# A change to a kernel

A Trainium2 kernel in raw Bass. Each change is traced through the code before it is run; then its result is given, and at the end why.

## The inputs

From the reference program:

~~~python
D_MODEL = 1024
BATCH = 1
SEQ = 256
DEPTH = 1
DEC_BATCH = 8
DEC_SEQ = 4
PAST_LEN = 2048
PAGE_SIZE = 128
LRU_WIDTH = D_MODEL
LRU_HEADS = 16
LRU_HEAD_DIM = LRU_WIDTH // LRU_HEADS
CONV_WIDTH = 4
LRU_C = 8.0
POOL_WIDTH = D_MODEL
POOL_WINDOWS = (2, 4, 8, 16)
POOL_GROUPS = len(POOL_WINDOWS)
POOL_GROUP_DIM = POOL_WIDTH // POOL_GROUPS
POOL_BUF = max(POOL_WINDOWS) - 1
N_EXPERTS = 32
TOP_K = 4
D_EXPERT = D_MODEL
SWIGLU_LIMIT = 7.0
SWIGLU_ALPHA = 1.702
PLE_DIM = 256
EPS = 1e-6
IN_COLS = LRU_WIDTH + POOL_WIDTH + 2 * D_MODEL
kernel_name = "hybrid_rglru_pool_moe_decode_step"
~~~

The reference program's inputs, by name, type and shape:

~~~text
x_prompt: float32 [1, 256, 1024]
x_sample: float32 [8, 4, 1024]
p_prompt: float32 [1, 1, 256, 256]
p_sample: float32 [1, 8, 4, 256]
state_lru_h: float32 [1, 8, 1024]
state_conv: float32 [1, 8, 3, 1024]
state_pool: float32 [1, 8, 15, 1024]
g_mix: float32 [1, 1024]
w_in: float32 [1, 1024, 4096]
conv_w: float32 [1, 4, 1024]
conv_b: float32 [1, 1024]
w_rg_a: float32 [1, 16, 64, 64]
b_rg_a: float32 [1, 1024]
w_rg_x: float32 [1, 16, 64, 64]
b_rg_x: float32 [1, 1024]
lru_lambda: float32 [1, 1024]
pool_w: float32 [1, 4, 256, 256]
pool_scale: float32 [1, 1024]
w_proj_a: float32 [1, 1024, 1024]
w_proj_b: float32 [1, 1024, 1024]
w_out: float32 [1, 1024, 1024]
g_moe: float32 [1, 1024]
w_router: float32 [1, 1024, 32]
b_router: float32 [1, 32]
w_gate_up: float32 [1, 32, 1024, 2048]
b_gate_up: float32 [1, 32, 2048]
w_down: float32 [1, 32, 1024, 1024]
b_down: float32 [1, 32, 1024]
g_ple: float32 [1, 1024]
w_ple_gate: float32 [1, 1024, 1024]
w_ple: float32 [1, 256, 1024]
g_ple_post: float32 [1, 1024]
g_final: float32 [1024]
~~~

## The kernel

This version passes the check below. Parts that the changes do not touch are left out, as marked.

~~~python
from contextlib import ExitStack
import concourse.bass as bass
from concourse import mybir
ALU = mybir.AluOpType
ACT = mybir.ActivationFunctionType
AX = mybir.AxisListType
F32 = mybir.dt.float32
BF16 = mybir.dt.bfloat16
I32 = mybir.dt.int32
U32 = mybir.dt.uint32
P = 128
D = 1024
KC = D // P
SEQ = 256
DB, DS = 8, 4
NTOK = SEQ + DB * DS
TT = 3
ROWS = [128, 128, 32]
TAIL = 48
CONV = 4
PB = 15
PG = 4
WIN = [2, 4, 8, 16]
HIST = DB * (PB + 1 + CONV - 1)
PLE = 256
EPS = 1e-6
NE = 32
TOPK = 4
CAP = 64
PASSES = -(-NTOK // CAP)
NCH = NE * PASSES
LIMIT, ALPHA = 7.0, 1.702
XA_W = (CONV - 1) + SEQ + DB * (CONV - 1 + DS)
XC_W = XA_W - (CONV - 1)
XB_W = PB + SEQ + DB * (PB + DS)
SLOTS = 6
FRONT = [("in", 0, 0), ("in", 2, 1), ("in", 1, 2), ("in", 3, 3), ("in", 4, 4), ("in", 5, 5),
         ("in", 6, 0), ("in", 7, 1), ("b", 0, 2), ("b", 1, 3), ("a", 0, 4), ("a", 1, 5),
         ("out", 0, 0), ("out", 1, 1)]
MOE_SLOT = [2, 3, 4, 5, 0, 1]
CHUNK_BANK = {"gate": 0, "hT": 0, "xT": 1, "up": 1, "x": 2, "out": 2}
B_S, B_Y = 3, [4, 5, 6]
PAIRS = NE // 2
GATE_LOADS, SMALL_LOADS = 4, 3
GU_PIECES, PIECES = KC // 2, KC // 2 + 2
BIAS_PARTS = 3
BIAS_ROWS = BIAS_PARTS * NE
V_GMIX, V_CW, V_CB, V_BRA, V_BRX, V_LAM, V_PS, V_GMOE, V_GPLE = 0, 8, 40, 48, 56, 64, 72, 80, 88
NVEC = 96
def front_pieces():
    uses, turn = [0] * SLOTS, {}
    for w, j, s in FRONT:
        turn[(w, j)] = (s, uses[s])
        uses[s] += 1
    return turn
def z_order():
    out = []
    for p in range(4):
        out += [2 * p, 2 * p + 1, 8 + 2 * p, 9 + 2 * p]
    return out + list(range(16, 32))
def plan_psum():
    turns, uses = {}, [0] * 8
    ring, at = [0, 1, 2, 7], [0]
    def take(name, bank=None):
        if bank is None:
            bank = ring[at[0] % 4]
            at[0] += 1
        turns[name] = (bank, uses[bank])
        uses[bank] += 1
    take("vec")
    for c in range(KC):
        take(("uT", c))
    order = z_order()
    for n, c in enumerate(order):
        take(("z", c))
        if n == 0:
            for i in range(3):
                take(("hist", i), 4 + i)
        if n % 4 == 3 and n < 16:
            for i in range(4):
                take(("gate", n // 4, i), 3 + i)
# ... lines 82 to 108 left out
def plan_tail():
    names = []
    for kind in ("x2T", "pg"):
        names += [(kind, t, h) for t in range(TT) for h in range(2)]
    return {name: (n % 8, n // 8) for n, name in enumerate(names)}
def chunk_turn(kind, n):
    turn = {"gate": 0, "hT": 1, "xT": 0, "up": 1, "x": -1, "out": 2}[kind]
    return CHUNK_BANK[kind], (max(0, 2 * n + turn) if isinstance(n, int) else n * 2 + turn)
def last_product(w, j):
    if w == "in":
        return ("z", [c for c in z_order() if c // 4 == j][-1])
    return ("out", j, TT - 1) if w == "out" else (w, 4 * j + 3)
def hybrid_layer(nc, x_prompt, x_sample, p_prompt, p_sample, state_lru_h, state_conv, state_pool,
# ... lines 122 to 126 left out
    turns, bank_uses = plan_psum()
    ctx = ExitStack()
    with ctx:
        def sb(name, shape, dt=F32):
            return ctx.enter_context(nc.sbuf_tensor(name, shape, dt))
        def sem(name):
            return ctx.enter_context(nc.semaphore(name))
        ps = ctx.enter_context(nc.psum_tensor("ps", [P, 8, 512], F32))
        ring = sb("ring", [P, SLOTS, KC, 512])
        x_tok = sb("x_tok", [P, TT, D])
        u_tok = sb("u_tok", [P, TT, D])
        work = sb("work", [P, 5, KC * NTOK])
        uT, ya, yb, ga, gb = (work[:, i, :].rearrange("p (c t) -> p c t", c=KC) for i in range(5))
        ident = sb("ident", [P, P])
        before = sb("before", [P, P], BF16)
# ... lines 142 to 149 left out
        vec = sb("vec", [P, NVEC])
# ... lines 151 to 157 left out
        tail_b = sb("tail_b", [P, KC, TAIL])
        xa = sb("xa", [P, 2, 2 * XA_W])
        mixed = sb("mixed", [P, 2, NTOK])
        inv_count = sb("inv_count", [P, PB])
        stat = sb("stat", [P, 5, 4, TT])
        root_spare = sb("root_spare", [P, TT])
# ... lines 164 to 181 left out
        xb, s1, s2 = (flat_x[:, k * 2 * XB_W:(k + 1) * 2 * XB_W].rearrange("p (c w) -> p c w", c=2)
                      for k in range(3))
        raw_hist = work[:, 3, 0:D]
        raw_conv = work[:, 3, D:2 * D]
        raw_vec = work[:, 4, 0:P]
        flat_w = work[:].rearrange("p a b -> p (a b)")
        state_z = flat_w[:, 0:2 * D].rearrange("p (i d) -> p i d", i=2)
        at = KC * NTOK
        bias = flat_w[:, at:at + 3 * D]
        at += 3 * D
        state_h = flat_w[:, at:at + D]
        bias_parts = flat_w[:, at:at + 3 * D // 2].bitcast(BF16)
        at += 3 * D // 2
        g_last = flat_w[:, at:at + D]
        ple = flat_w[:, 5 * KC * NTOK - TT * D:5 * KC * NTOK].rearrange("p (t d) -> p t d", t=TT)
        g_post = gate_x[:].rearrange("p c w -> p (c w)")
        p_tok = gate_a[:].rearrange("p c w -> p (c w)")[:, 0:TT * PLE].rearrange("p (t c) -> p t c", t=TT)
        wple = poolw[:].rearrange("p a b c -> p (a b c)").rearrange("p (k c) -> p k c", k=2)
        pT = mixed
        square_row = xa[:].rearrange("p a b -> p (a b)")[:, 0:D]
        xg = flat_w[:, 0:KC * CAP].rearrange("p (c s) -> p c s", c=KC)
        gate = flat_w[:, 512:1024]
        up = flat_w[:, 1024:1536]
        sg = flat_w[:, 1536:2048]
        sel = flat_w[:, 2048:2048 + TT * CAP].rearrange("p (t s) -> p t s", s=CAP)
        hT = gate_a[:].rearrange("p c w -> p (c w)")[:, 0:KC * CAP].rearrange("p (c s) -> p c s", s=CAP)
        x_rows = gate_a[:].rearrange("p c w -> p (c w)")[:, 512:1024]
        used = poolw[:].rearrange("p a b c -> p (a b c)")
        o_pair = used[:, 0:D]
# ... lines 211 to 221 left out
        landed = [sem(f"ring_landed{s}") for s in range(SLOTS)]
        filled = [sem(f"psum_filled{b}") for b in range(8)]
        emptied = [sem(f"psum_emptied{b}") for b in range(8)]
        x_landed = [sem(f"x_landed{t}") for t in range(TT)]
        piece_landed = [sem(f"piece_landed{q}") for q in range(PIECES)]
        piece_used_up = [sem(f"piece_used_up{q}") for q in range(PIECES)]
        vec_landed = [sem(f"vec_landed{i}") for i in range(2)]
        hist_landed = sem("hist_landed")
        gates_landed = sem("gates_landed")
        small_landed = sem("small_landed")
        consts_set = sem("consts_set")
        gates_zeroed = sem("gates_zeroed")
        lam_abs = sem("lam_abs")
        lam_exp = sem("lam_exp")
        u_ready = sem("u_ready")
        xc_ready = sem("xc_ready")
        decay_ready = sem("decay_ready")
        square_ready = sem("square_ready")
        mult_ready = sem("mult_ready")
        h_scanned = sem("h_scanned")
        ya_ready = sem("ya_ready")
        mixed_ready = sem("mixed_ready")
        merged_ready = sem("merged_ready")
        x_back = sem("x_back")
# ... lines 246 to 271 left out
        dve_step = sem("dve_step")
        act_step = sem("act_step")
        pool_step = sem("pool_step")
        squares = [sem(f"squares{g}") for g in range(5)]
# ... lines 276 to 278 left out
        stat_set = sem("stat_set")
        pads_set = sem("pads_set")
        x3_ready = sem("x3_ready")
        wts_raw = sem("wts_raw")
        def tok(t):
            return slice(t * P, t * P + ROWS[t])
        def prompt_samples(buf, pad):
            return buf[:, pad:pad + SEQ], \
                buf[:, pad + SEQ:pad + SEQ + DB * (pad + DS)].rearrange("p (b w) -> p b w", b=DB)
        def quarter(q):
            rows = ring[:, MOE_SLOT[q // 2], :, :].rearrange("p a b -> p (a b)").rearrange("p (k c) -> p k c", k=4)
            return rows[:, 2 * (q % 2):2 * (q % 2) + 2, :]
        def whole_piece(q):
            return ring[:, MOE_SLOT[q], :, :].rearrange("p a b -> p (a b)")
        def column_half(name):
            t, half = (name[2], name[1]) if name[0] == "out" else (name[1], name[2])
            at = ROWS[t] * half if t == TT - 1 else 0
            return slice(at, at + ROWS[t])
        def wait_filled(eng, name):
            bank, turn = turns[name]
            eng.wait_ge(filled[bank], turn + 1)
            return bank
        def wait_read(eng, name):
            bank, turn = turns[name]
            eng.wait_ge(emptied[bank], turn + 1)
        def begin_chunk(eng, kind, n):
            bank, turn = chunk_turn(kind, n)
            eng.wait_ge(emptied[bank], turn + bank_uses[bank])
            return bank
        def chunk_filled(eng, kind, n):
            bank, turn = chunk_turn(kind, n)
            eng.wait_ge(filled[bank], turn + (bank_uses[bank] + 1))
            return bank
        def chunk_read(eng, kind, n):
            bank, turn = chunk_turn(kind, n)
            eng.wait_ge(emptied[bank], turn + (bank_uses[bank] + 1))
        def pair_bank(i):
            return B_Y[i % 3], i // 3
        tail_turns = plan_tail()
        def wait_tail_filled(eng, name):
            bank, turn = tail_turns[name]
            eng.wait_ge(t_filled[bank], turn + 1)
            return bank
        def wait_tail_read(eng, name):
            bank, turn = tail_turns[name]
            eng.wait_ge(t_emptied[bank], turn + 1)
        class Chain:
            def __init__(self, eng, s):
                self.eng, self.s, self.n = eng, s, 0
            def __call__(self, ins):
                ins.then_inc(self.s, 1)
                self.n += 1
                return self.n
            def need(self, n):
                self.eng.wait_ge(self.s, n)
            def link(self, ins):
                self.need(self(ins))
        FRONT_IN = {"in": w_in[0], "a": w_proj_a[0], "b": w_proj_b[0], "out": w_out[0]}
        vectors = [(V_GMIX, g_mix), (V_CW, conv_w), (V_CB, conv_b), (V_BRA, b_rg_a), (V_BRX, b_rg_x),
                   (V_LAM, lru_lambda), (V_PS, pool_scale), (V_GMOE, g_moe), (V_GPLE, g_ple)]
        shares = [vectors[:5], vectors[5:]]
        def load_vectors(eng, part):
            for at, v in shares[part]:
                rows = v.rearrange("a (c p) -> (a c) p", p=P) if v is not conv_w \
                    else v.rearrange("a k (c p) -> (a k c) p", p=P)
                eng.dma_start(raw_vec[at:at + rows.shape[0], :], rows).then_inc(vec_landed[part], 16)
        block = ctx.enter_context(nc.Block())
        @block.sync
        def _(sp):
            def piece(dst_slot, src):
                return sp.dma_start(ring[:, dst_slot, :, :], src.rearrange("(k p) c -> p k c", p=P))
            def front_piece_used(w, j):
                bank, turn = turns[last_product(w, j)]
                sp.wait_ge(filled[bank], turn + 1)
            for t in range(2):
                sp.dma_start(x_tok[:, t, :], x_prompt[0, P * t:P * t + P, :]).then_inc(x_landed[t], 16)
            sp.dma_start(x_tok[0:32, 2, :], x_sample.rearrange("b t d -> (b t) d")).then_inc(x_landed[2], 16)
            sp.wait_ge(gates_zeroed, 2)
            for dst, w in ((gate_a, w_rg_a), (gate_x, w_rg_x)):
                heads = w[0].rearrange("(c q) i j -> q i c j", q=2)
                for q in range(2):
                    sp.dma_start(dst[64 * q:64 * q + 64, :, 64 * q:64 * q + 64], heads[q]).then_inc(gates_landed, 16)
            for i in range(2):
                sp.wait_ge(vec_landed[i], 16 * len(shares[i]))
            holder = {}
            for w, j, s in FRONT:
                if (w, j) == ("in", 1):
                    sp.wait_ge(hist_landed, 16 * 3)
                    sp.dma_start(poolw[:], pool_w[0].rearrange("g (k p) c -> p g k c", p=P)).then_inc(small_landed, 16)
                    sp.dma_start(wrouter[:], w_router[0].rearrange("(k p) e -> p k e", p=P)).then_inc(small_landed, 16)
                    sp.dma_start(brouter[:], b_router[0:1, :].partition_broadcast(P)).then_inc(small_landed, 16)
                if s in holder:
                    front_piece_used(*holder[s])
                piece(s, FRONT_IN[w][:, 512 * j:512 * j + 512]).then_inc(landed[s], 16)
                holder[s] = (w, j)
            gu_rows = w_gate_up[0].rearrange("e k c -> (e k) c")
            dn_rows = w_down[0].rearrange("e k c -> (e k) c")
            def piece_used(q, n):
                if q == GU_PIECES - 1 or q == PIECES - 1:
                    chunk_filled(sp, "up" if q < GU_PIECES else "out", n - 1)
                else:
                    sp.wait_ge(piece_used_up[q], n)
            def expert_piece(q, e):
                if q < GU_PIECES:
                    src = gu_rows[bass.ds(e * D + 2 * P * q, 2 * P), :].rearrange("(p k) c -> p (k c)", k=2)
                else:
                    src = dn_rows[bass.ds(e * D + 4 * P * (q - GU_PIECES), 4 * P), :] \
                        .rearrange("(p k) c -> p (k c)", k=4)
                sp.dma_start(whole_piece(q), src).then_inc(piece_landed[q], 16)
            for q in range(PIECES):
                front_piece_used(*holder[MOE_SLOT[q]])
                expert_piece(q, 0)
            with sp.Fori(1, NE) as e:
                for q in range(PIECES):
                    piece_used(q, e)
                    expert_piece(q, e)
            sp.wait_ge(passes_ready, 1)
            passes = sp.value_load(passes_i[0:1, 0:1], min_val=1, max_val=PASSES)
            with sp.If(passes > 1):
# ... lines 398 to 406 left out
            for t in range(TT):
                sp.wait_ge(y_ready, t + 1)
                dst = y_prompt[0, P * t:P * t + P, :] if t < 2 else y_sample.rearrange("b t d -> (b t) d")
                sp.dma_start(dst, y_tok[0:ROWS[t], t, :]).then_inc(y_stored, 16)
            sp.wait_ge(y_stored, 16 * TT)
        @block.gpsimd
        def _(pool):
            nc.gpsimd.memset(ident[:], 0.0).then_inc(pool_step, 1)
            nc.gpsimd.memset(before[:], 1.0).then_inc(pool_step, 1)
            pool.wait_ge(pool_step, 2)
            nc.gpsimd.affine_select(out=ident[:], in_=ident[:], compare_op=ALU.not_equal, fill=1.0, base=0,
                                    pattern=[[-1, P]], channel_multiplier=1).then_inc(consts_set, 1)
            nc.gpsimd.affine_select(out=before[:], in_=before[:], compare_op=ALU.is_gt, fill=0.0, base=0,
                                    pattern=[[1, P]], channel_multiplier=-1).then_inc(consts_set, 1)
            nc.gpsimd.memset(ones[:], 1.0).then_inc(consts_set, 1)
            nc.gpsimd.iota(iota_cap[:], pattern=[[1, CAP]], base=0, channel_multiplier=0,
# ... lines 423 to 458 left out
            for dst, src in stores:
                pool.dma_start(dst, src).then_inc(state_stored, 16)
            pool.wait_ge(state_stored, 16 * (len(stores) + 1))
            wait_filled(pool, ("a", KC - 1))
            for i in range(BIAS_PARTS):
# ... lines 464 to 474 left out
        def _(pe):
            def begin(name):
                bank, turn = turns[name]
                if turn:
                    pe.wait_ge(emptied[bank], turn)
                return bank
            def turn_block(bank, col, src, rows, width=P):
                return pe.transpose(ps[0:width, bank, col:col + rows], src, ident[0:rows, 0:rows])
            def product(name, pairs, out, ready=None):
                b = begin(name)
                for k, (lhs, rhs) in enumerate(pairs):
                    if ready is not None:
                        pe.wait_ge(ready, k + 1)
                    mm = pe.matmul(out(b), lhs, rhs, start=(k == 0), stop=(k == len(pairs) - 1))
                mm.then_inc(filled[b], 1)
            def wait_piece(w, j):
                s, turn = piece_turn[(w, j)]
                pe.wait_ge(landed[s], 16 * (turn + 1))
                return s
            def channel_block(name, s, c, rhs):
                col = (c % 4) * P
                product(name, [(ring[:, s, k, col:col + P], rhs[:, k, :]) for k in range(KC)],
                        lambda b: ps[:, b, 0:NTOK])
            def column_products(kind, t, rows, weights):
                names = [("out", h, t) if kind == "out" else (kind, t, h) for h in range(2)]
                if t < TT - 1:
                    for name, w in zip(names, weights):
                        product(name, list(zip(rows, w)), lambda b: ps[0:ROWS[t], b, :],
                                merged_ready if name == ("out", 0, 0) else None)
                    return
                banks = [begin(name) for name in names]
                for k, row in enumerate(rows):
                    for name, w, b in zip(names, weights, banks):
                        mm = pe.matmul(ps[column_half(name), b, :], row, w[k], start=(k == 0),
                                       stop=(k == len(rows) - 1))
                        if k == len(rows) - 1:
                            mm.then_inc(filled[b], 1)
            pe.wait_ge(consts_set, 5)
            for i in range(2):
                pe.wait_ge(vec_landed[i], 16 * len(shares[i]))
            b = begin("vec")
            turn_block(b, 0, raw_vec[0:NVEC, :], NVEC).then_inc(filled[b], 1)
            pe.wait_ge(u_ready, TT)
            for c in range(KC):
                b = begin(("uT", c))
                for t in range(TT):
                    mm = turn_block(b, t * P, u_tok[0:ROWS[t], t, c * P:c * P + P], ROWS[t])
                mm.then_inc(filled[b], 1)
            def turn_histories():
                pe.wait_ge(hist_landed, 16 * 3)
                for i in range(3):
                    b = begin(("hist", i))
                    for c in range(3 * i, min(3 * i + 3, KC)):
                        turn_block(b, (c % 3) * HIST, raw_hist[:, c * P:c * P + P], P)
                        mm = turn_block(b, (c % 3) * HIST + P, raw_conv[0:24, c * P:c * P + P], 24)
                    mm.then_inc(filled[b], 1)
            wait_read(pe, ("uT", KC - 2))
            wait_read(pe, ("uT", KC - 1))
            seen = set()
            for n, c in enumerate(z_order()):
                s, _ = piece_turn[("in", c // 4)]
                if c // 4 not in seen:
                    wait_piece("in", c // 4)
                    seen.add(c // 4)
                channel_block(("z", c), s, c, uT)
                if n == 0:
                    turn_histories()
                if n % 4 == 3 and n < 16:
                    p = n // 4
                    if p == 0:
                        pe.wait_ge(gates_landed, 16 * GATE_LOADS)
                    pe.wait_ge(xc_ready, p + 1)
                    for i in range(4):
                        w = gate_a if i < 2 else gate_x
                        product(("gate", p, i), [(w[:, 2 * p + i % 2, :], xc[:, i % 2, :])],
                                lambda b: ps[:, b, 0:XC_W])
# ... lines 551 to 560 left out
            def turn_state(i, src):
                for h in range(2):
                    b = begin(("state", i, h))
                    for c in range(4):
                        mm = turn_block(b, c * P, src[:, 4 * h + c, :], P, TAIL)
                    mm.then_inc(filled[b], 1)
            turn_state(0, tail_a)
            turn_state(1, tail_b)
# ... lines 569 to 575 left out
            for t in range(TT):
                b = begin(("pT", t))
                for k in range(2):
                    mm = turn_block(b, k * P, p_tok[0:ROWS[t], t, k * P:k * P + P], ROWS[t])
                mm.then_inc(filled[b], 1)
            for c in range(KC):
                s = wait_piece("a", c // 4)
                channel_block(("a", c), s, c, ya)
            slots = [wait_piece("out", half) for half in range(2)]
            def turn_residual(t):
                for h in range(2):
                    wait_read(pe, ("out", h, t))
                for h in range(2):
                    b = begin(("xT", t, h))
                    for c in range(4):
                        mm = turn_block(b, c * P, x_tok[0:ROWS[t], t, (4 * h + c) * P:(4 * h + c) * P + P], ROWS[t])
                    mm.then_inc(filled[b], 1)
            def router_logits(t):
                for h in range(2):
                    wait_read(pe, ("xT", t, h))
                M = min(ROWS[t], 64)
                for r in range(0, ROWS[t], M):
                    for k in range(KC):
                        mm = pe.matmul(ps[r:r + M, b, t * NE:t * NE + NE], uT[:, k, t * P + r:t * P + r + M],
                                       wrouter[:, k, :], start=(k == 0), stop=(k == KC - 1))
                return mm
# ... lines 602 to 614 left out
            def embed(t, halves):
                if t == TT - 1:
                    column_products("ple", t, [pT[:, k, tok(t)] for k in range(2)],
                                    [[wple[:, k, 512 * h:512 * h + 512] for k in range(2)] for h in range(2)])
                    return
                for h in halves:
                    product(("ple", t, h), [(pT[:, k, tok(t)], wple[:, k, 512 * h:512 * h + 512]) for k in range(2)],
                            lambda b: ps[0:ROWS[t], b, :])
# ... lines 623 to 633 left out
            def half(g):
                return slice(g * CAP, g * CAP + CAP)
            def gather(n):
                pe.wait_ge(sel_ready, n + 1)
                b = begin_chunk(pe, "x", n)
                for t in range(TT):
                    for g in range(2):
                        mm = pe.matmul(ps[half(g), b, :], sel[:, t, :], x_tok[:, t, 512 * g:512 * g + 512],
                                       start=(t == 0), stop=(t == TT - 1))
                mm.then_inc(filled[b], 1)
            def turn_rows(kind, n, blocks):
                b = begin_chunk(pe, kind, n)
                for j, block in enumerate(blocks):
                    mm = pe.transpose(ps[:, b, j * P:j * P + P], block, ident[:])
                mm.then_inc(filled[b], 1)
# ... lines 649 to 652 left out
            def begin_sums(kind, n, pick, at):
                b = begin_chunk(pe, kind, n)
                for g in range(2):
                    pe.matmul(ps[half(g), b, :], pick[0:BIAS_ROWS, :],
                              bias_parts[0:BIAS_ROWS, at + 512 * g:at + 512 * g + 512],
                              start=True, stop=False)
# ... lines 659 to 697 left out
            with pe.Fori(0, passes) as c:
                with pe.Fori(0, PAIRS) as e2:
# ... lines 700 to 724 left out
                    for t in range(TT):
# ... lines 726 to 728 left out
                        for h in range(2):
                            bank, turn = pair_bank(2 * t + h)
                            pe.matmul(ps[column_half(("y", t, h)), bank, :], sel_wT[:, t, 0:ROWS[t]],
                                      o_pair[:, 512 * h:512 * h + 512], start=True, stop=True).then_inc(filled[bank], 1)
            def begin_tail(name):
                bank, turn = tail_turns[name]
                if turn:
                    pe.wait_ge(t_emptied[bank], turn)
                return bank
# ... lines 738 to 746 left out
            def gate_rows(k, h):
                return quarter(k // 2)[:, k % 2, 512 * h:512 * h + 512]
# ... lines 749 to 765 left out
                            mm.then_inc(t_filled[b], 1)
        @block.scalar
        def _(act):
            step = Chain(act, act_step)
            load_vectors(act, 0)
            def square_sums(g, t, src, scratch):
                nc.scalar.activation(scratch[0:ROWS[t], :], src, ACT.Square,
                                     accum_out=stat[0:ROWS[t], g, 0, t:t + 1]).then_inc(squares[g], 1)
            act.wait_ge(stat_set, 1)
            for t in range(TT):
                act.wait_ge(x_landed[t], 16)
                if t:
                    act.wait_ge(squares[0], t)
                square_sums(0, t, x_tok[0:ROWS[t], t, :], work[:, 0, 0:D])
            act.wait_ge(means[0], 1)
            nc.scalar.activation(stat[:, 0, 2, :], stat[:, 0, 1, :], ACT.Sqrt).then_inc(roots[0], 1)
            act.wait_ge(lam_abs, 1)
            nc.scalar.activation(lam[:, 2, :], lam[:, 1, :], ACT.Exp, scale=-1.0).then_inc(lam_exp, 1)
            def z_block(name, buf, pad, hist, tail_buf):
                b = wait_filled(act, name)
                main, samples = prompt_samples(buf, pad)
                nc.scalar.copy(main, ps[:, b, 0:SEQ])
                nc.scalar.copy(samples[:, :, pad:], ps[:, b, SEQ:NTOK].rearrange("p (b t) -> p b t", b=DB))
                nc.scalar.copy(samples[:, :, 0:pad], hist.rearrange("p (b t) -> p b t", b=DB))
                nc.scalar.copy(tail_buf, ps[:, b, NTOK - TAIL:NTOK]).then_inc(emptied[b], 1)
            def z_lru(p, i):
                c = 2 * p + i
                z_block(("z", c), xa[:, p % 2, i * XA_W:(i + 1) * XA_W], CONV - 1, hist_conv[:, c, :],
                        tail_a[:, c, :])
            def z_pool(p, i):
                c = 2 * p + i
                act.wait_ge(mixed_ready, p) if p else act.wait_ge(pads_set, 1)
                z_block(("z", 8 + c), xb[:, i, :], PB, hist_pool[:, c, :], tail_b[:, c, :])
            def lru_gates(p):
                if p:
                    act.wait_ge(h_scanned, p)
                for i in range(4):
# ... lines 803 to 805 left out
                    nc.scalar.activation(dst[:, i % 2, :], ps[:, b, 0:XC_W], ACT.Sigmoid,
                                         bias=vec[:, bias + c:bias + c + 1]).then_inc(emptied[b], 1)
                if p == 0:
                    act.wait_ge(lam_set, 1)
# ... lines 810 to 817 left out
            def lru_mult(p):
                act.wait_ge(square_ready, p + 1)
                nc.scalar.activation(r_.rearrange("p c w -> p (c w)"), xa[:, p % 2, 0:2 * XC_W], ACT.Sqrt) \
                    .then_inc(mult_ready, 1)
            def lru_out(p):
                act.wait_ge(h_scanned, p + 1)
                for i in range(2):
                    nc.scalar.copy(ya[:, 2 * p + i, 0:SEQ], xc[:, i, 0:SEQ])
                    last = nc.scalar.copy(ya[:, 2 * p + i, SEQ:NTOK].rearrange("p (b t) -> p b t", b=DB),
                                          xc[:, i, SEQ:XC_W].rearrange("p (b w) -> p b w", b=DB)[:, :, CONV - 1:])
                last.then_inc(ya_ready, 1)
            def pool_out(g):
                for e in range(2):
                    b = wait_filled(act, ("pool", g, e))
                    c = 2 * g + e
                    nc.scalar.activation(yb[:, c, :], ps[:, b, 0:NTOK], ACT.Identity,
                                         scale=vec[:, V_PS + c:V_PS + c + 1]).then_inc(emptied[b], 1)
            def z_gate(c):
                b = wait_filled(act, ("z", c))
                dst = ga[:, c - 16, :] if c < 24 else gb[:, c - 24, :]
                nc.scalar.activation(dst, ps[:, b, 0:NTOK], ACT.Sigmoid).then_inc(emptied[b], 1)
            for i in range(3):
                wait_read(act, ("hist", i))
# ... lines 841 to 887 left out
            def embedded(t, h):
                b = wait_filled(act, ("ple", t, h))
                nc.scalar.copy(ple[0:ROWS[t], t, 512 * h:512 * h + 512], ps[column_half(("ple", t, h)), b, :]) \
                    .then_inc(emptied[b], 1)
            for t, h in ((0, 0), (0, 1), (2, 0), (2, 1), (1, 0)):
                embedded(t, h)
            def copy_inputs(n):
                b = chunk_filled(act, "x", n)
                nc.scalar.copy(x_rows, ps[:, b, :]).then_inc(emptied[b], 1)
# ... lines 897 to 904 left out
            act.wait_ge(means[2], 1)
            nc.scalar.activation(stat[:, 2, 2, :], stat[:, 2, 1, :], ACT.Sqrt).then_inc(roots[2], 1)
            act.wait_ge(squares[1], TT)
            for t in range(TT):
                nc.scalar.copy(x2[0:ROWS[t], t, :], x_tok[0:ROWS[t], t, :]).then_inc(x1_copied, 1)
            act.wait_ge(passes_ready, 1)
            passes = act.value_load(passes_i[0:1, 0:1], min_val=1, max_val=PASSES)
            with act.Fori(0, passes) as c:
                with act.Fori(0, PAIRS) as e2:
                    m = c * PAIRS + e2
                    for i in range(2):
# ... lines 916 to 919 left out
                        if i == 1:
                            act.wait_ge(filled[B_S], m + (bank_uses[B_S] + 1))
                            nc.scalar.copy(sel_wT.rearrange("p t s -> p (t s)"), ps[:, B_S, 0:TT * P]) \
                                .then_inc(emptied[B_S], 1)
                        b = chunk_filled(act, "out", n)
                        rows = o_pair[CAP * i:CAP * i + CAP, :]
                        nc.scalar.copy(rows[:, 0:512], ps[0:CAP, b, :])
                        nc.scalar.copy(rows[:, 512:1024], ps[CAP:2 * CAP, b, :]).then_inc(emptied[b], 1)
            for t in range(TT):
                for i in range(2 * TT):
# ... lines 930 to 932 left out
                if t:
                    act.wait_ge(squares[3], t)
                square_sums(3, t, x2[0:ROWS[t], t, :], square_tail)
            act.wait_ge(means[3], 1)
            nc.scalar.activation(stat[:, 3, 2, :], stat[:, 3, 1, :], ACT.Sqrt).then_inc(roots[3], 1)
            act.wait_ge(x2_squared, 1)
            for t in range(TT):
                R = ROWS[t]
                if t:
                    act.wait_ge(x3_ready, t)
                for half in range(2):
                    b = wait_tail_filled(act, ("pg", t, half))
                    nc.scalar.activation(sig[0:R, half, :], ps[column_half(("pg", t, half)), b, :], ACT.Sigmoid,
                                         scale=stat[0:R, 3, 3, t:t + 1]).then_inc(t_emptied[b], 1)
                nc.scalar.activation(root_spare[0:R, t:t + 1], stat[0:R, 3, 3, t:t + 1], ACT.Sqrt)
                act.wait_ge(x3_ready, t + 1)
                square_sums(4, t, x2[0:R, t, :], square_tail)
                act.wait_ge(means[4], t + 1)
                nc.scalar.activation(stat[0:R, 4, 2, t:t + 1], stat[0:R, 4, 1, t:t + 1], ACT.Sqrt) \
                    .then_inc(roots[4], 1)
                if t < TT - 1:
                    nc.scalar.activation(sig_spare[0:R, t:t + 1], stat[0:R, 3, 3, t:t + 1], ACT.Sigmoid)
        @block.vector
        def _(dve):
            step = Chain(dve, dve_step)
            V = nc.vector
            V.memset(stat[:], 1.0).then_inc(stat_set, 1)
            V.memset(gate_a[:], 0.0).then_inc(gates_zeroed, 1)
            V.memset(gate_x[:], 0.0).then_inc(gates_zeroed, 1)
            V.memset(topf[:], -1.0)
            V.memset(wts[:], 1.0)
            for k in range(PB):
                V.memset(inv_count[:, k:k + 1], 1.0 / (k + 1))
            step.link(V.memset(xa[:].rearrange("p b (c w) -> p (b c) w", c=2)[:, :, 0:CONV - 1], 0.0))
            def mean(g, rows, cols):
                V.tensor_scalar(stat[0:rows, g, 1, cols], stat[0:rows, g, 0, cols], 1.0 / D, EPS,
                                ALU.mult, ALU.add).then_inc(means[g], 1)
            dve.wait_ge(squares[0], TT)
            mean(0, P, slice(0, TT))
            dve.wait_ge(roots[0], 1)
            step.link(V.reciprocal(stat[:, 0, 3, :], stat[:, 0, 2, :]))
            for t in range(TT):
                V.tensor_scalar(u_tok[0:ROWS[t], t, :], x_tok[0:ROWS[t], t, :], stat[0:ROWS[t], 0, 3, t:t + 1], None,
                                ALU.mult).then_inc(u_ready, 1)
            dve.wait_ge(u_ready, TT)
            V.memset(xb[:, :, 0:PB], 0.0).then_inc(pads_set, 1)
            b = wait_filled(dve, "vec")
            V.tensor_copy(vec[:], ps[:, b, 0:NVEC]).then_inc(emptied[b], 1)
            wait_read(dve, "vec")
            for c in range(KC):
                b = wait_filled(dve, ("uT", c))
                V.tensor_scalar(uT[:, c, :], ps[:, b, 0:NTOK], vec[:, V_GMIX + c:V_GMIX + c + 1], None,
                                ALU.mult).then_inc(emptied[b], 1)
            for i in range(BIAS_PARTS):
                rows = slice(NE * i, NE * i + NE)
                V.tensor_copy(expert_col[rows, 0:NE], ident[rows, rows])
                V.tensor_copy(expert_col[rows, NE:NE + 1], ident[rows, NE * i:NE * i + 1])
            for c in range(3):
                b = wait_filled(dve, ("hist", c))
                V.tensor_copy(hist[:, 3 * c:min(3 * c + 3, KC), :],
                              ps[:, b, 0:(min(3 * c + 3, KC) - 3 * c) * HIST].rearrange("p (c w) -> p c w", w=HIST)) \
                    .then_inc(emptied[b], 1)
            lm = vec[:, V_LAM:V_LAM + KC]
            L = [lam[:, k, :] for k in range(12)]
# ... lines 997 to 1010 left out
            V.tensor_scalar(L[6], L[11], -8.0, None, ALU.mult)
            V.tensor_scalar(L[7], L[11], 8.0, None, ALU.mult).then_inc(lam_set, 1)
            def conv(p):
                for i in range(2):
# ... lines 1015 to 1101 left out
            def turned(dst, bank, t, at):
                return V.tensor_tensor(dst, ps[:, bank, :].rearrange("p (c t) -> p c t", c=4)[:, :, 0:ROWS[t]],
                                       vec[:, at:at + 4].unsqueeze(2).to_broadcast([P, 4, ROWS[t]]), ALU.mult)
            def inverse_root(g, t):
                R = ROWS[t]
                dve.wait_ge(squares[g], t + 1)
                mean(g, R, slice(t, t + 1))
                dve.wait_ge(roots[g], t + 1)
                return V.reciprocal(stat[0:R, g, 3, t:t + 1], stat[0:R, g, 2, t:t + 1])
            def add_out(t):
                for half in range(2):
                    b = wait_filled(dve, ("out", half, t))
                    x_half = x_tok[0:ROWS[t], t, 512 * half:512 * half + 512]
                    V.tensor_tensor(x_half, x_half, ps[column_half(("out", half, t)), b, :], ALU.add) \
                        .then_inc(emptied[b], 1)
            def channels_of(t):
                for h in range(2):
                    b = wait_filled(dve, ("xT", t, h))
                    turned(uT[:, 4 * h:4 * h + 4, tok(t)], b, t, V_GMOE + 4 * h).then_inc(emptied[b], 1)
# ... lines 1121 to 1132 left out
            for t in range(TT):
                R = ROWS[t]
# ... lines 1135 to 1163 left out
            def select(n):
                for t in range(TT):
                    last = V.tensor_scalar(sel[:, t, :], iota_cap[:], slot[:, t, bass.ds(n, 1)]
                                           if not isinstance(n, int) else slot[:, t, n:n + 1],
                                           stat[:, 1, 3, t:t + 1], ALU.is_equal, ALU.mult)
                last.then_inc(sel_ready, 1)
            def pick_expert(dst, e):
                col = expert_col[0:BIAS_ROWS, bass.ds(e, 1)] if not isinstance(e, int) else expert_col[0:BIAS_ROWS, e:e + 1]
                return V.tensor_copy(dst[0:BIAS_ROWS, :], col.to_broadcast([BIAS_ROWS, CAP]))
# ... lines 1173 to 1191 left out
            def by_channel(bank):
                return ps[:, bank, :].rearrange("p (j g s) -> p g j s", j=4, g=2)
            def in_halves(buf):
                return buf.rearrange("p (g j) s -> p g j s", g=2)
            def gathered(n):
                b = chunk_filled(dve, "xT", n)
                V.tensor_tensor(in_halves(xg), by_channel(b), in_halves(xg_gain), ALU.mult).then_inc(emptied[b], 1)
# ... lines 1199 to 1205 left out
            for t in range(TT):
                R = ROWS[t]
# ... lines 1208 to 1261 left out
            for t in range(TT):
                R = ROWS[t]
# ... lines 1264 to 1275 left out
_INS = ["x_prompt", "x_sample", "p_prompt", "p_sample", "state_lru_h", "state_conv", "state_pool", "g_mix", "w_in",
# ... lines 1277 to 1279 left out
_OUTS = [(1, SEQ, D), (DB, DS, D), (1, 1, D), (1, 1, CONV - 1, D), (1, 1, PB, D),
         (1, DB, D), (1, DB, CONV - 1, D), (1, DB, PB, D)]
def kernel(**inputs):
# ... lines 1283 to 1288 left out
    for name in _INS:
        a = _np.ascontiguousarray(inputs[name])
        arrays[f"in_{name}"] = a
        args.append(nc.dram_tensor(f"in_{name}", a.shape, _mybir.dt.from_np(a.dtype), kind="ExternalInput").ap())
    for i, shape in enumerate(_OUTS):
        args.append(nc.dram_tensor(f"out_{i}", shape, F32, kind="ExternalOutput").ap())
# ... lines 1295 to 1298 left out
~~~

## The check

Each version is built for the chip and then run in the instruction-level simulator with its race detector on. The run must end, and the outputs must be finite and agree with the reference within bounds. A version can fail by a data race, a semaphore race, a deadlock, NaN or inf, wrong values, a read of memory that it has not written, or a refusal by the build. The simulator fills memory that was never written with NaN and refuses most reads of bytes that still belong to an earlier tile.

## Change 1, to the kernel above

~~~diff
--- before.py
+++ after.py
@@ -67,9 +67,13 @@
             at[0] += 1
         turns[name] = (bank, uses[bank])
         uses[bank] += 1
-    take("vec")
-    for c in range(KC):
-        take(("uT", c))
+    for c in range(KC - 1):
+        take(("uT", c), [0, 1, 2, 7, 3, 4, 5][c])
+    take("vec0", 6)
+    take("rstd", 6)
+    take(("uT", KC - 1), 0)
+    take("vec1", 6)
+    at[0] = 1
     order = z_order()
     for n, c in enumerate(order):
         take(("z", c))
@@ -198,6 +202,8 @@
         p_tok = gate_a[:].rearrange("p c w -> p (c w)")[:, 0:TT * PLE].rearrange("p (t c) -> p t c", t=TT)
         wple = poolw[:].rearrange("p a b c -> p (a b c)").rearrange("p (k c) -> p k c", k=2)
         pT = mixed
+        rstd_row, rstd_diag = mixed[:, 0, :], mixed[:, 1, :]
+        ones_f = tail_b[:].rearrange("p c w -> p (c w)")[:, 0:P]
         square_row = xa[:].rearrange("p a b -> p (a b)")[:, 0:D]
         xg = flat_w[:, 0:KC * CAP].rearrange("p (c s) -> p c s", c=KC)
         gate = flat_w[:, 512:1024]
@@ -233,7 +239,9 @@
         gates_zeroed = sem("gates_zeroed")
         lam_abs = sem("lam_abs")
         lam_exp = sem("lam_exp")
-        u_ready = sem("u_ready")
+        ones_set = sem("ones_set")
+        diag_ready = sem("diag_ready")
+        first_landed = sem("first_half_landed")
         xc_ready = sem("xc_ready")
         decay_ready = sem("decay_ready")
         square_ready = sem("square_ready")
@@ -353,15 +361,18 @@
             for t in range(2):
                 sp.dma_start(x_tok[:, t, :], x_prompt[0, P * t:P * t + P, :]).then_inc(x_landed[t], 16)
             sp.dma_start(x_tok[0:32, 2, :], x_sample.rearrange("b t d -> (b t) d")).then_inc(x_landed[2], 16)
+            def half_piece(k0):
+                rows = FRONT_IN["in"][P * k0:P * k0 + 4 * P, 0:512].rearrange("(k p) c -> p k c", p=P)
+                return sp.dma_start(ring[:, FRONT[0][2], k0:k0 + 4, :], rows)
+            half_piece(0).then_inc(first_landed, 16)
+            half_piece(4).then_inc(landed[FRONT[0][2]], 16)
+            holder = {FRONT[0][2]: FRONT[0][:2]}
             sp.wait_ge(gates_zeroed, 2)
             for dst, w in ((gate_a, w_rg_a), (gate_x, w_rg_x)):
                 heads = w[0].rearrange("(c q) i j -> q i c j", q=2)
                 for q in range(2):
                     sp.dma_start(dst[64 * q:64 * q + 64, :, 64 * q:64 * q + 64], heads[q]).then_inc(gates_landed, 16)
-            for i in range(2):
-                sp.wait_ge(vec_landed[i], 16 * len(shares[i]))
-            holder = {}
-            for w, j, s in FRONT:
+            for w, j, s in FRONT[1:]:
                 if (w, j) == ("in", 1):
                     sp.wait_ge(hist_landed, 16 * 3)
                     sp.dma_start(poolw[:], pool_w[0].rearrange("g (k p) c -> p g k c", p=P)).then_inc(small_landed, 16)
@@ -493,6 +504,16 @@
                 return s
             def channel_block(name, s, c, rhs):
                 col = (c % 4) * P
+                if name == ("z", z_order()[0]):
+                    b = begin(name)
+                    for k in range(KC):
+                        if k % 4 == 0:
+                            pe.wait_ge(first_landed, 16) if k == 0 else pe.wait_ge(landed[s], 16)
+                        wait_read(pe, ("uT", k))
+                        mm = pe.matmul(ps[:, b, 0:NTOK], ring[:, s, k, col:col + P], rhs[:, k, :],
+                                       start=(k == 0), stop=(k == KC - 1))
+                    mm.then_inc(filled[b], 1)
+                    return
                 product(name, [(ring[:, s, k, col:col + P], rhs[:, k, :]) for k in range(KC)],
                         lambda b: ps[:, b, 0:NTOK])
             def column_products(kind, t, rows, weights):
@@ -510,16 +531,29 @@
                         if k == len(rows) - 1:
                             mm.then_inc(filled[b], 1)
             pe.wait_ge(consts_set, 5)
-            for i in range(2):
-                pe.wait_ge(vec_landed[i], 16 * len(shares[i]))
-            b = begin("vec")
-            turn_block(b, 0, raw_vec[0:NVEC, :], NVEC).then_inc(filled[b], 1)
-            pe.wait_ge(u_ready, TT)
-            for c in range(KC):
-                b = begin(("uT", c))
-                for t in range(TT):
-                    mm = turn_block(b, t * P, u_tok[0:ROWS[t], t, c * P:c * P + P], ROWS[t])
-                mm.then_inc(filled[b], 1)
+            def turn_input(c, t):
+                b = turns[("uT", c)][0]
+                mm = turn_block(b, t * P, x_tok[0:ROWS[t], t, c * P:c * P + P], ROWS[t])
+                if t == TT - 1:
+                    mm.then_inc(filled[b], 1)
+            for t in range(TT):
+                pe.wait_ge(x_landed[t], 16)
+                for c in range(KC - 1):
+                    turn_input(c, t)
+                if t == 1:
+                    pe.wait_ge(vec_landed[0], 16 * len(shares[0]))
+                    b = begin("vec0")
+                    turn_block(b, 0, raw_vec[0:V_LAM, :], V_LAM).then_inc(filled[b], 1)
+            pe.wait_ge(ones_set, 1)
+            pe.wait_ge(diag_ready, TT)
+            b = begin("rstd")
+            for t in range(TT):
+                mm = pe.matmul(ps[:, b, t * P:t * P + ROWS[t]], ones_f[0:ROWS[t], :],
+                               rstd_diag[0:ROWS[t], tok(t)], start=True, stop=True)
+            mm.then_inc(filled[b], 1)
+            begin(("uT", KC - 1))
+            for t in range(TT):
+                turn_input(KC - 1, t)
             def turn_histories():
                 pe.wait_ge(hist_landed, 16 * 3)
                 for i in range(3):
@@ -528,9 +562,7 @@
                         turn_block(b, (c % 3) * HIST, raw_hist[:, c * P:c * P + P], P)
                         mm = turn_block(b, (c % 3) * HIST + P, raw_conv[0:24, c * P:c * P + P], 24)
                     mm.then_inc(filled[b], 1)
-            wait_read(pe, ("uT", KC - 2))
-            wait_read(pe, ("uT", KC - 1))
-            seen = set()
+            seen = {0}
             for n, c in enumerate(z_order()):
                 s, _ = piece_turn[("in", c // 4)]
                 if c // 4 not in seen:
@@ -538,6 +570,9 @@
                     seen.add(c // 4)
                 channel_block(("z", c), s, c, uT)
                 if n == 0:
+                    pe.wait_ge(vec_landed[1], 16 * len(shares[1]))
+                    b = begin("vec1")
+                    turn_block(b, 0, raw_vec[0:NVEC, :], NVEC).then_inc(filled[b], 1)
                     turn_histories()
                 if n % 4 == 3 and n < 16:
                     p = n // 4
@@ -772,13 +807,14 @@
                 nc.scalar.activation(scratch[0:ROWS[t], :], src, ACT.Square,
                                      accum_out=stat[0:ROWS[t], g, 0, t:t + 1]).then_inc(squares[g], 1)
             act.wait_ge(stat_set, 1)
-            for t in range(TT):
+            nc.scalar.activation(root_spare[:, 0:1], stat[:, 0, 2, 0:1], ACT.Sqrt)
+            for t in (0, TT - 1):
                 act.wait_ge(x_landed[t], 16)
-                if t:
-                    act.wait_ge(squares[0], t)
-                square_sums(0, t, x_tok[0:ROWS[t], t, :], work[:, 0, 0:D])
+                square_sums(0, t, x_tok[0:ROWS[t], t, :], u_tok[:, t, :])
             act.wait_ge(means[0], 1)
             nc.scalar.activation(stat[:, 0, 2, :], stat[:, 0, 1, :], ACT.Sqrt).then_inc(roots[0], 1)
+            b = wait_filled(act, "rstd")
+            nc.scalar.copy(rstd_row, ps[:, b, 0:NTOK]).then_inc(emptied[b], 1)
             act.wait_ge(lam_abs, 1)
             nc.scalar.activation(lam[:, 2, :], lam[:, 1, :], ACT.Exp, scale=-1.0).then_inc(lam_exp, 1)
             def z_block(name, buf, pad, hist, tail_buf):
@@ -957,6 +993,7 @@
             step = Chain(dve, dve_step)
             V = nc.vector
             V.memset(stat[:], 1.0).then_inc(stat_set, 1)
+            V.memset(ones_f, 1.0).then_inc(ones_set, 1)
             V.memset(gate_a[:], 0.0).then_inc(gates_zeroed, 1)
             V.memset(gate_x[:], 0.0).then_inc(gates_zeroed, 1)
             V.memset(topf[:], -1.0)
@@ -967,22 +1004,30 @@
             def mean(g, rows, cols):
                 V.tensor_scalar(stat[0:rows, g, 1, cols], stat[0:rows, g, 0, cols], 1.0 / D, EPS,
                                 ALU.mult, ALU.add).then_inc(means[g], 1)
-            dve.wait_ge(squares[0], TT)
+            dve.wait_ge(x_landed[1], 16)
+            step.link(V.tensor_tensor(u_tok[:, 1, :], x_tok[:, 1, :], x_tok[:, 1, :], ALU.mult))
+            step.link(V.tensor_reduce(stat[:, 0, 0, 1:2], u_tok[:, 1, :], AX.X, ALU.add))
+            dve.wait_ge(squares[0], TT - 1)
             mean(0, P, slice(0, TT))
             dve.wait_ge(roots[0], 1)
             step.link(V.reciprocal(stat[:, 0, 3, :], stat[:, 0, 2, :]))
-            for t in range(TT):
-                V.tensor_scalar(u_tok[0:ROWS[t], t, :], x_tok[0:ROWS[t], t, :], stat[0:ROWS[t], 0, 3, t:t + 1], None,
-                                ALU.mult).then_inc(u_ready, 1)
-            dve.wait_ge(u_ready, TT)
-            V.memset(xb[:, :, 0:PB], 0.0).then_inc(pads_set, 1)
-            b = wait_filled(dve, "vec")
-            V.tensor_copy(vec[:], ps[:, b, 0:NVEC]).then_inc(emptied[b], 1)
-            wait_read(dve, "vec")
+            dve.wait_ge(consts_set, 5)
+            for t in range(TT):
+                R = ROWS[t]
+                V.tensor_scalar(rstd_diag[0:R, tok(t)], ident[0:R, 0:R], stat[0:R, 0, 3, t:t + 1], None,
+                                ALU.mult).then_inc(diag_ready, 1)
+            b = wait_filled(dve, "vec0")
+            V.tensor_copy(vec[:, 0:V_LAM], ps[:, b, 0:V_LAM]).then_inc(emptied[b], 1)
+            wait_read(dve, "vec0")
+            wait_read(dve, "rstd")
             for c in range(KC):
                 b = wait_filled(dve, ("uT", c))
-                V.tensor_scalar(uT[:, c, :], ps[:, b, 0:NTOK], vec[:, V_GMIX + c:V_GMIX + c + 1], None,
-                                ALU.mult).then_inc(emptied[b], 1)
+                V.scalar_tensor_tensor(out=uT[:, c, :], in0=ps[:, b, 0:NTOK], scalar=vec[:, V_GMIX + c:V_GMIX + c + 1],
+                                       in1=rstd_row, op0=ALU.mult, op1=ALU.mult).then_inc(emptied[b], 1)
+            V.memset(xb[:, :, 0:PB], 0.0).then_inc(pads_set, 1)
+            b = wait_filled(dve, "vec1")
+            V.tensor_copy(vec[:, V_LAM:NVEC], ps[:, b, V_LAM:NVEC]).then_inc(emptied[b], 1)
+            wait_read(dve, "vec1")
             for i in range(BIAS_PARTS):
                 rows = slice(NE * i, NE * i + NE)
                 V.tensor_copy(expert_col[rows, 0:NE], ident[rows, rows])
~~~

### Trace

1. Hunks in order.
- `plan_psum`: "vec" and the ring takes for uT go; uT0 to uT6 take banks 0,1,2,7,3,4,5, then vec0 (6), rstd (6), uT7 (0), vec1 (6), with `at[0] = 1`.
- Views: `rstd_row` and `rstd_diag` in `mixed`, `ones_f` in `tail_b`.
- Semaphores: `u_ready` goes; `ones_set`, `diag_ready`, `first_landed` come.
- SP: the first weight piece goes as two halves; the vec_landed waits go; the loop runs over `FRONT[1:]`.
- PE: z0 waits per k; x_tok is transposed directly, vec0 mid-way, then rstd matmuls, uT7, and vec1 after z0.
- ACT: dummy Sqrt, squares for t=0 and 2 only, copy of rstd.
- DVE: ones memset, square of t=1, diagonals, vec0, scaled uT, later pads, vec1.

2. Bank turns by hand. Bank 0: uT0 turn 0, uT7 turn 1. Bank 6: vec0 0, rstd 1, vec1 2. The old code had nine ring takes, and 9 % 4 = 1, so `at[0] = 1` keeps the z bank sequence. z0 is bank 1 turn 1; hist is banks 4 (turn 1), 5 (turn 1), 6 (turn 3); the next z's are bank 2 turn 1, bank 7 turn 1, bank 0 turn 2; gate p=0 takes banks 3 to 6 at turns 1, 2, 2, 4. `chunk_filled` and `begin_chunk` add `bank_uses`, so changed use counts carry through. PE's issue order per bank matches: on 6 it is vec0, rstd, vec1, hist2.

3. Does anything deadlock at the start? PE runs t=0,1,2 with `x_landed[t]`, vec0 after t=1 needing `vec_landed[0]` (80, loaded first thing on ACT). Then `diag_ready` 3, which needs squares 2, means, roots, reciprocal and `consts_set` 5. None of those needs PE work. `begin("rstd")` waits emptied[6] >= 1; DVE empties vec0 after its diagonals, needing filled[6] >= 1, already issued. ACT copies rstd at filled[6] >= 2 and raises emptied[6] to 2; DVE passes `wait_read(dve, "rstd")`, then reads uT0, giving emptied[0] = 1, which releases `begin(("uT", KC - 1))`. DVE waits for uT7 at filled[0] >= 2 only at c=7. The chain advances.

4. After that: z0 waits emptied[1] >= 1, then per k. k=0 needs emptied[0] >= 1; k=3 needs emptied[7] >= 1; k=7 needs emptied[0] >= 2. All come from the DVE loop, which no longer waits on PE after uT7. vec1 waits emptied[6] >= 2 and `vec_landed[1]` 64; its load is in lines left out, and the old PE also waited for it before any z. DVE then takes vec1, raising emptied[6] to 3 for hist2. ACT's wait for `lam_abs` follows its rstd copy, so it does not hold rstd back.

5. Can emptied[6] be met by the wrong engine, since DVE and ACT both raise it? ACT's increment requires rstd filled, whose matmuls follow `begin("rstd")`, which required DVE's increment. vec1 follows emptied >= 2. Each value has one possible producer, so there is no ambiguity.

6. Bank conflicts: DVE reads vec0 in bank 6 while PE might write rstd there; the begin wait of 1 separates them. DVE reads uT1 in bank 1 while PE writes uT7 in bank 0, a different bank. vec1 versus ACT's read of rstd: emptied 2. hist0 in bank 4 needs emptied[4] >= 1, the read of uT5. Each reuse has its wait.

7. Interleaved transposes: for t=0 PE touches seven banks, returning at t=1 and t=2 to columns 128:256 and 256:288. The Trainium skill states that a first_mm clears bits, not data, and transposes packed into one bank are fine since nothing accumulates. The same holds for the three rstd matmuls, each start and stop on disjoint columns. The increment at t=2 follows the earlier ones, and PE matmuls complete in program order.

8. rstd arithmetic: `ones_f[0:R, :]` is [R,128], `rstd_diag[0:R, tok(t)]` is [R,R]; lhsT.T @ rhs gives [128,R] with rstd[n] on every partition. The off-diagonal zeros are written, because ident times the scalar covers the whole [R,R] block. For t=2, R=32, columns 256:288. ACT copies 288 columns, all written. Then uT = x^T * g_mix * rstd, the product formed before.

9. `scalar_tensor_tensor`: in0 is PSUM, in1 SBUF, the scalar an SBUF [P,1], all starting at partition 0. One tensor input comes from PSUM, which VectorE allows. The output is SBUF.

10. stat: the `stat[:]` memset of 1.0 precedes `stat_set`. The dummy Sqrt reads stat[:,0,2,0:1] = 1.0 and writes `root_spare[:, 0:1]`, initialised on read. Its later overwrite by the real Sqrt comes after `means[0]`, which depends on later ACT increments. Column 1 comes from DVE's reduce; both steps use `step.link`, so the same-engine read-after-write that the Trainium skill calls unsafe is waited for. Rows 32 to 127 of column 2 stay 1.0. `squares[0]` counts 2 = TT - 1.

11. The dropped `act.wait_ge(squares[0], t)` protected a shared scratch. The scratch is now u_tok[:,0,:], u_tok[0:32,2,:], and DVE's u_tok[:,1,:]: disjoint, so nothing is left to protect.

12. Pads: where is `flat_x`? Its definition is left out; `x_back` suggests x_tok is reused and reloaded. If it is x_tok, PE's transposes are now new readers. The pad memset was moved after the loop that waits every uT filled, so PE is finished, ACT's squares were waited at 2, and DVE's own read was linked. If it is u_tok, those same waits cover the scratch writes. Either reading closes.

13. `mixed`: DVE's pooling writes it later; PE's read of rstd_diag ended before filled[6] = 2, and DVE waited emptied[6] 2 behind it. DVE's own reads of rstd_row ended before uT was released, on which every pool z depends. `tail_b`: ACT's first tail write follows its rstd wait, after the matmuls read `ones_f`.

14. Weight halves: rows 0:512 to k 0:4 on `first_landed`, rows 512:1024 to k 4:8 on `landed[0]` at 16. z0 waits for each at k=0 and k=4; `seen = {0}` is then honest for c=1. Does slot 0 reuse break the count? ("in",6,0) finds slot 0 in `holder`, waits on the last z of piece 0, then raises landed[0] to 32, which is turn 1. ("in",1) is still in FRONT[1:], so the small loads still happen.

15. vec: columns 0:64 are GMIX, CW, CB, BRA, BRX, exactly share 0; 64:96 arrive from vec1 after both shares landed. raw_vec lies in work row 4, overwritten only by z_gate of c >= 24, which PE issues after vec1. `lm` is used after `wait_read(dve, "vec1")`. The old square scratch in work row 0 is gone.

16. Removed `u_ready`: all printed users are rewritten. SP's vec_landed waits guarded no bytes of the pieces it loads. The left-out Pool lines were not changed by the diff, and nothing printed suggests they use it.

17. Weighing: no fault reached. The riskiest new access is the pad memset over a buffer PE may now be reading; `wait_filled(dve, ("uT", c))` over all c closes it. Next is rstd_row, closed by `wait_read(dve, "rstd")`. The residual risk lies in left-out lines and in the positional order of `tensor_reduce` arguments. The forecast is a pass.

Verdict before the run: it passes the check (chance of passing: 84 in 100).

### Result

The version passed the check. It also gave the right result on a Trainium2 chip.

## Why change 1 passed

A near version failed with a data race:

~~~text
RaceCondition: Single-core race (core 0)
READ(ident) without proper synchronization with prior op WRITE(ident) which is Pool instruction #8, but this READ is only synchronized with Pool instructions through #4.
Prior Instruction I-264 :  PL TensorScalarAffineSelect out=[dt.float32@ident_set:[[128, 128], [1, 128]]] in=[R[Pool_val_1065353216_265], dt.float32@ident_set:[[128, 128], [1, 128]]] base=0 pattern=[[-1, 128]] channel_multiplier=1 compare_op=AluOpType.not_equal fill_value=nan  update:S[consts_set]++1
[cut]
~~~

From that version to this one:

~~~diff
--- before.py
+++ after.py
@@ -1012,4 +1012,5 @@
             dve.wait_ge(roots[0], 1)
             step.link(V.reciprocal(stat[:, 0, 3, :], stat[:, 0, 2, :]))
+            dve.wait_ge(consts_set, 5)
             for t in range(TT):
                 R = ROWS[t]
~~~

The easiest place to break is the first vector-engine read of `ident`. `V.tensor_scalar(rstd_diag[0:R, tok(t)], ident[0:R, 0:R], ...)` stands before `wait_filled(dve, "vec0")`, so no printed wait before it carries the tensor engine's own `pe.wait_ge(consts_set, 5)` across. The statistics waits do not cover it either: `x_landed[1]`, `squares[0]` and `roots[0]` come from DMA and ACT.

The line that keeps it right is `dve.wait_ge(consts_set, 5)`. The near version differs only in lacking it. Its message names the prior op as the Pool affine select that writes `ident` and increments `consts_set`, Pool instruction #8, and says the read is synchronized only through #4. The message does not print the reader; it is likely the `rstd_diag` product.

In the kernel before the change, the printed vector-engine reads of `ident`, the `expert_col` copies, came after `wait_filled(dve, "vec")`. The transpose that fills that bank is issued after `consts_set` 5, so those reads were covered through PE.

The deciding rule comes from the code and the message. The Trainium skill agrees that engines run independently and meet only through semaphores.

The trace in hindsight. The forecast was right, but the trace did not argue the decisive order. Step 3 lists "`consts_set` 5" only as something that cannot deadlock, and step 17 names the pad memset as the riskiest access; the `ident` read is the one the near run shows to be exposed.

Step 15 is false in "overwritten only by z_gate of c >= 24". `raw_vec` is flat columns 9216 to 9343, and `ple` covers 8448 to 11519, so the `embedded` copy of `("ple", 0, 1)` writes there too. That copy comes later, so the close stands.

Step 12 rested on a guess about `flat_x`, and steps 4, 13 and 16 partly on left-out lines. The pass settles in the tested run that these accesses are ordered.

To carry over. When a change makes an engine read a constant earlier than its first read used to come, check that this engine itself waits for the constant's writer, since the old cover may have come only through a later wait on another engine.
